# A change to a kernel

A Trainium2 kernel in raw Bass. Each change is traced through the code before it is run; then its result is given, and at the end why.

## The inputs

From the reference program:

~~~python
D_MODEL = 1024
BATCH = 1
SEQ = 1024
DEPTH = 1
MIX_WIDTH = D_MODEL
HG_HEADS = 4
HG_DK = 128
HG_DV = 128
HG_KEY_WIDTH = HG_HEADS * HG_DK
HG_VAL_WIDTH = HG_HEADS * HG_DV
HG_CHUNK = 64
ATT_HEADS = 8
ATT_KV_HEADS = 2
ATT_GROUP = ATT_HEADS // ATT_KV_HEADS
ATT_HD = 64
ATT_Q_WIDTH = ATT_HEADS * ATT_HD
ATT_KV_WIDTH = ATT_KV_HEADS * ATT_HD
WINDOW = 128
ATT_BLOCK = 128
HG_COLS = 2 * HG_KEY_WIDTH + 2 * HG_VAL_WIDTH
ATT_COLS = ATT_Q_WIDTH + 2 * ATT_KV_WIDTH
IN_COLS = HG_COLS + ATT_COLS
D_FF = 2816
CONV_W = 3
EPS = 1e-6
POOL_WINDOWS = (2, 4, 8, 16)
N_POOL_GROUPS = len(POOL_WINDOWS)
POOL_GROUP_DIM = D_MODEL // 8
POOL_W = N_POOL_GROUPS * POOL_GROUP_DIM
FOX_HEADS = 8
FOX_HEAD_DIM = 64
FOX_W = FOX_HEADS * FOX_HEAD_DIM
Q_BLOCK = 128
OFF_POOL = 0
OFF_Q = OFF_POOL + POOL_W
OFF_K = OFF_Q + FOX_W
OFF_V = OFF_K + FOX_W
OFF_F = OFF_V + FOX_W
OFF_GP = OFF_F + FOX_HEADS
OFF_GF = OFF_GP + D_MODEL
IN_W = OFF_GF + D_MODEL
N_MEM = 256
X_HEADS = 4
def setup_inputs(seed=0):
    out = dict(first_inputs(seed))
    for name, value in second_inputs(seed + 1).items():
        if name != "x":
            out[name + "_2"] = value
    return out
def setup_inputs(seed=0):
    import zlib
    import numpy as np
    out = dict(_drawn_inputs(seed))
    spreads = {}
    factors = {'b_attn': 3.208,
     'hg_norm_w': 4.715,
     'sinks': 8.0,
     'norm_ffn_w': 3.562,
     'conv_b': 4.933,
     'conv_b_2': 8.0}
    for name, (base, spread) in spreads.items():
        noise = np.random.default_rng([zlib.crc32(name.encode()), seed]).standard_normal(out[name].shape)
        drawn = base * np.exp(spread * noise) if base else spread * noise
        out[name] = __import__('jax').numpy.asarray(drawn.astype(out[name].dtype))
    for name, factor in factors.items():
        out[name] = (out[name] * factor).astype(out[name].dtype)
    return out
~~~

## The kernel

This version passes the check below. Parts that the changes do not touch are left out, as marked.

~~~python
from contextlib import ExitStack
import concourse.bass as bass
from concourse import mybir
F32 = mybir.dt.float32
F32R = mybir.dt.float32r
BF16 = mybir.dt.bfloat16
I32 = mybir.dt.int32
U8 = mybir.dt.uint8
ALU = mybir.AluOpType
ACT = mybir.ActivationFunctionType
AX = mybir.AxisListType
P = 128
T = 1024
D = 1024
KT = D // P
# ... lines 16 to 20 left out
MEM = 256
EPS = 1e-6
NEG = -1e30
HG = 4
# ... lines 25 to 34 left out
PCOL = {}
for _t, _rows in enumerate(PARAM_ROWS):
# ... lines 37 to 43 left out
def weight_segments(a):
# ... lines 45 to 52 left out
    return {
# ... lines 54 to 60 left out
        "in1_a2": (1, [(2, cols(w_in, 2048 + CH, 0))]),
# ... lines 62 to 80 left out
def segment_bases(segments):
    used, out = [0, 0, 0], {}
    for name, (iters, chunks) in segments.items():
        out[name] = list(used)
        for slot, _ in chunks:
            used[slot] += iters
    return out
def program(nc, a, out):
    segments = weight_segments(a)
    bases = segment_bases(segments)
    def use(name, pos, i):
        slot = segments[name][1][pos][0]
        assert [s for s, _ in segments[name][1]].count(slot) == 1
# ... lines 94 to 102 left out
    with ExitStack() as ctx:
        def sb(name, shape, dt=F32):
# ... lines 105 to 114 left out
        UH, UHf = two_names("UH", [P, KT, T])
        UL, ULf = two_names("UL", [P, KT, T])
# ... lines 117 to 143 left out
        PS = ctx.enter_context(nc.psum_tensor("PS", [P, 8, HALF], F32))
# ... lines 145 to 148 left out
        def half(h):
            return slice(h * HALF, (h + 1) * HALF)
        def pc(name, j=0):
            t, at, _ = PCOL[name]
            return prm[:, t, at + j:at + j + 1]
        xres = dram("xres", (D, T))
        zq1 = dram("zq1", (HG * P, T))
        zf1 = dram("zf1", (HG * P, T))
        zg1 = dram("zg1", (HG * P, T))
# ... lines 158 to 166 left out
        mk = dram("mk", (512, MEM))
# ... lines 168 to 191 left out
        class Stage:
# ... lines 193 to 197 left out
            def count(self, what, total):
                return counter(f"{type(self).__name__.lower()}_{what}", total)
# ... lines 200 to 212 left out
        def half_tiles(pe, H, L, fs, k, n_k, h, banks, full=None):
            for f in fs:
                for j, (w, u) in enumerate(((H, UH), (H, UL), (L, UH))):
# ... lines 216 to 228 left out
        class Enter(Stage):
# ... lines 230 to 249 left out
            def keep(self, act, h):
# ... lines 251 to 255 left out
                for j, t in enumerate((aHf, aLf)):
# ... lines 257 to 259 left out
            def bank(self, h, k):
                return 4 + k % 4 if h == 0 else (5, 7, 1, 3, 5, 7, 5, 7)[k]
            def scalar(self, act):
                prow = PR.rearrange("p (t n) -> p t n", t=4)
                act.wait_ge(consts_ready, 1)
                for t, names in enumerate(PARAM_ROWS):
                    for name, n in names:
                        _, at, _ = PCOL[name]
# ... lines 268 to 292 left out
                for h in range(2):
# ... lines 294 to 302 left out
                    for k in range(KT):
                        act.wait_ge(*self.x_full(KT * h + k + 1))
                        act.activation(UH[:, k, half(h)], PS[:, self.bank(h, k), :], ACT.Copy, scale=pc("norm_mix_w", k))\
# ... lines 306 to 325 left out
            def scaled_tiles(self, pe, h, ks):
                for k in ks:
# ... lines 328 to 332 left out
                    for b in range(4):
                        tr = pe.transpose(PS[:, self.bank(h, k), b * P:(b + 1) * P], XN[:, 4 * h + b, k * P:(k + 1) * P], ident[:])
# ... lines 335 to 353 left out
            def vector(self, dve):
# ... lines 355 to 370 left out
                def low(h):
                    for k in range(KT):
                        dve.wait_ge(*self.hi[h](k + 1))
                        dve.scalar_tensor_tensor(out=UL[:, k, half(h)], in0=PS[:, self.bank(h, k), :], scalar=pc("norm_mix_w", k),
                                                 in1=UH[:, k, half(h)].bitcast(F32), op0=ALU.mult, op1=ALU.subtract).then_inc(self.lo[h].sem, 1)
# ... lines 376 to 387 left out
                _, at, _ = PCOL["lb_logits"]
# ... lines 389 to 403 left out
        class HalfNorm:
            def __init__(self, phases, banks, y=None, residual=None, store=False, on_tensor=(), kept=False):
# ... lines 406 to 408 left out
                kinds = [kind for kind, _ in phases]
# ... lines 410 to 480 left out
            def join_weights(self, dve):
                (t, at, n), (t2, at2, _) = (PCOL[name] for _, name in self.phases)
# ... lines 483 to 551 left out
            def high(self, act, h, ks):
                for k in ks:
                    act.wait_ge(*self.u_ready[h](self.u0 + k + 1))
                    act.activation(UH[:, k, half(h)], self.weighted_input(h, k), ACT.Copy).then_inc(self.hi[h].sem, 1)
            def high_weighted(self, act, h, ks):
                for k in ks:
                    act.wait_ge(*self.xn[h](k + 1))
                    act.activation(UH[:, k, half(h)], XT[:, k, half(h)], ACT.Copy, scale=pc(self.phases[-1][1], k)).then_inc(self.hi[h].sem, 1)
            def low_weighted(self, dve, h, ks):
                for k in ks:
                    dve.wait_ge(*self.hi[h](k + 1))
                    dve.scalar_tensor_tensor(out=UL[:, k, half(h)], in0=XT[:, k, half(h)], scalar=pc(self.phases[-1][1], k),
                                             in1=UH[:, k, half(h)].bitcast(F32), op0=ALU.mult, op1=ALU.subtract).then_inc(self.lo[h].sem, 1)
            def low(self, dve, h, k):
                dve.wait_ge(*self.hi[h](k + 1))
                dve.tensor_tensor(UL[:, k, half(h)], self.weighted_input(h, k), UH[:, k, half(h)].bitcast(F32),
# ... lines 568 to 582 left out
        class Join(Stage):
# ... lines 584 to 587 left out
            def setup(self):
                self.full, self.free = self.count("full", 2 * KT), self.count("free", 2 * KT)
                self.res = [self.count(f"res{h}", 16) for h in range(2)]
                for h, seg in enumerate(self.segs):
                    for pos in range(2):
                        release(seg, pos, self.full, h * KT + 2 * pos + 2, 4)
            def tile(self, pe, n):
# ... lines 595 to 600 left out
                if n == 0:
                    pe.wait_ge(*first.lo(1))
                    pe.wait_ge(*first.o_lo(HG - 1))
# ... lines 604 to 606 left out
                H, L = weights(slot, KT)
                for k in range(KT):
                    half_tiles(pe, H, L, (f,), k, KT, h, {f: n % 4}, self.full)
# ... lines 610 to 644 left out
        class FFN(Stage):
# ... lines 646 to 735 left out
            def product_input(self, p, k):
                h0, h1 = half(0), half(1)
                if p == 1:
                    return UH[:, k, h1], UL[:, k, h1]
                if p == 2:
                    return UH[:, 4 + k, h1], UL[:, 4 + k, h1]
                if p == 4:
                    return UH[:, 4 + k, h0], UL[:, 4 + k, h0]
                if p == 5:
                    return aH[:, k // 2, half(k % 2)], aL[:, k // 2, half(k % 2)]
                if p == 6:
                    return UL[:, k, h0], XTr[:, k, h1]
                if p == 7:
                    return UH[:, k, h0], XTr[:, k, h0]
# ... lines 750 to 762 left out
            def taps(self, g, f, col0):
                def col(name, base):
                    t, at, _ = PCOL[name]
# ... lines 766 to 770 left out
            def head(self, pe):
                for h in range(2):
                    for slot, full in ((0, self.g_full), (1, self.u_full)):
# ... lines 774 to 777 left out
                        H, L = weights(slot, KT)
                        for k in range(KT):
# ... lines 780 to 782 left out
                            half_tiles(pe, H, L, (0, 1), k, KT, h, (4 * slot + h, 4 * slot + 2 + h), full if h else self.head_half if slot else None)
            def product_of(self, pe, c, p):
# ... lines 785 to 800 left out
                H, L = self.operand(WH, c, j), self.operand(WL, c, j)
                for k in range(4):
                    uh, ul = self.product_input(p, k)
                    for i, (w, u) in enumerate(((H, uh), (H, ul), (L, uh))):
                        mm = pe.matmul(PS[:, 4 * which + self.BLOCK[p], :], w[:, k, :], u, start=(p in (1, 2, 5) and k == 0 and i == 0), stop=(k == 3 and i == 2), skip_group_check=True)
                mm.then_inc(self.m_full.sem, 1)
            def part(self, pe, n, m):
                slot = self.SLOTS[n % 3]
                H, L = weights(slot, 2)
                ah, al = self.ring(UH, aH, n), self.ring(UL, aL, n)
                for k in range(2):
                    for j, (w, u) in enumerate(((H, ah), (H, al), (L, ah))):
# ... lines 813 to 819 left out
            def parts(self, pe, n, ms):
# ... lines 821 to 823 left out
                for m in ms:
# ... lines 825 to 828 left out
                    mm = self.part(pe, n, m)
# ... lines 830 to 833 left out
            def last_parts(self, pe):
# ... lines 835 to 838 left out
                for m in range(KT):
                    self.part(pe, n, m)
                    self.part(pe, n + 1, m).then_inc(self.y_full.sem, 1)
# ... lines 842 to 880 left out
            def scalar(self, act):
# ... lines 882 to 900 left out
                def gate_tap(g, f):
                    _, _, w2, b = self.taps(g, f, 0)
# ... lines 903 to 909 left out
                def up_taps(g):
                    if not self.second:
                        return
                    for f in self.halves(g):
                        _, _, w2, b = self.taps(g, f, 22)
# ... lines 915 to 918 left out
                def ring_high(n):
                    act.wait_ge(*self.loaded(n))
                    act.activation(self.ring(UH, aH, n), self.ring(ULf, aLf, n), ACT.Copy).then_inc(self.a_hi.sem, 1)
# ... lines 922 to 936 left out
                input_high(1, UL[:, 0:4, half(0)], XT[:, 0:4, half(1)])
                input_high(2, UH[:, 0:4, half(0)], XT[:, 0:4, half(0)])
# ... lines 939 to 999 left out
            def vector(self, dve):
# ... lines 1001 to 1042 left out
                def gate(g, f):
                    w0, w1, _, _ = self.taps(g, f, 0)
                    older(self.g[f], self.tokens_of(0, f), w0, w1, self.tap, self.at(g, f), self.c1, self.c2)
                def up_conv(g, f):
                    w0, w1, _, _ = self.taps(g, f, 22)
# ... lines 1048 to 1059 left out
                def ring_low(n):
                    dve.wait_ge(*self.a_hi(n + 1))
                    dve.tensor_tensor(self.ring(UL, aL, n), self.ring(ULf, aLf, n), self.ring(UH, aH, n).bitcast(F32), ALU.subtract).then_inc(self.a_low.sem, 1)
# ... lines 1063 to 1088 left out
                input_low(1, XTr[:, lo4, h1], XT[:, lo4, h1], UL[:, lo4, h0])
                combine(0, 11)
                input_low(2, XTr[:, lo4, h0], XT[:, lo4, h0], UH[:, lo4, h0])
# ... lines 1092 to 1110 left out
                for g in range(2, FG):
                    c, more = 2 * g - 2, g + 1 < FG
                    for part in range(2):
                        d = c + part
                        combine(d, 21)
                        combine(d, 22)
                        (up if part else gate)(g, 1)
                        if part and not more:
# ... lines 1119 to 1122 left out
                        elif part:
                            ring_low(1)
                        (up if part else gate)(g, 0)
# ... lines 1126 to 1288 left out
                        pool.wait_ge(*self.product(2 * self.GROUPS - 2, 4))
                    elif n < 3:
                        pool.wait_ge(*self.product(2 * self.GROUPS - 1, 4 if slot else 3))
                    else:
                        pool.wait_ge(*self.chunk_done(n - 3))
                    for j in range(5):
                        if j < 4:
                            cols = slice(j * HALF, (j + 1) * HALF)
                            pool.tensor_copy(wh[slot][:, cols], raw[n % 2][:, cols]).then_inc(self.rows_hi.sem, 1)
                        if j:
                            cols = slice((j - 1) * HALF, j * HALF)
                            pool.wait_ge(*self.rows_hi(4 * n + j))
                            ins = pool.tensor_tensor(wl[slot][:, cols], raw[n % 2][:, cols], wh[slot][:, cols].bitcast(F32), ALU.subtract)
                    ins.then_inc(self.rows_ready.sem, 1)
                for c in range(2 * self.GROUPS):
                    units(c)
                for n in range(self.CHUNKS):
                    rows(n)
            def held(self):
                return {self.SLOTS[n % 3]: self.chunk_done(n) for n in range(self.CHUNKS - 3, self.CHUNKS)}
        class First(Stage):
            follows = True
            CHUNKS = (("v", 0, "in1_v_mk", 0), ("mk", 0, "in1_v_mk", 1), ("mk", 1, "mem", 0), ("mv", 0, "mem", 1), ("mv", 1, "mem_g", 0),
                      ("g", 0, "mem_g", 1), ("f", 1, "in1_fq2", 0), ("q", 1, "in1_fq2", 1), ("v", 1, "in1_vg2", 0), ("g", 1, "in1_vg2", 1),
                      ("a", 0, "in1_a_kv", 0), ("kv", 0, "in1_a_kv", 1), ("a", 1, "in1_a2", 0))
            AHEAD = 8
            STEPS = 9
            HEADS_AT = (9, 11, 13)
            def __init__(self, name, enter):
                self.enter = enter
                super().__init__(name)
            @staticmethod
            def parts(what):
# ... lines 1322 to 1328 stand in the diff
                self.n = n
                self.h_full, self.h_done = c("project_full", 4), c("project_z_done", 4)
                self.q_full, self.q_done = c("projecttokens_full", n), c("projecttokens_free", n)
                self.zst = [c(f"project_z_stored{j}", 16 * uses) for j, uses in enumerate((2, 2, 11, 10))]
                release("in1_fq", 0, self.h_full, 2, 0)
                release("in1_fq", 1, self.h_full, 4, 0)
                at = 0
                for what, _, seg, pos in self.CHUNKS:
                    at += self.parts(what)
                    release(seg, pos, self.q_full, at, 0)
                self.m_full, self.m_hi, self.m_lo = c("half_acc1", KT), c("half_hi0", KT), c("half_lo0", KT)
                per_head = {"f_loaded": 16, "q_loaded": 16, "v_loaded": 16, "g_loaded": 16, "fk": 2, "scan": 8, "dd": 14, "ex": 7, "mr": 7, "pl": 8, "pr": 8, "e0": 2}
                def s(what):
                    return c("hgrn_" + what, HG * per_head.get(what, 1))
                self.f_loaded, self.q_loaded, self.v_loaded, self.g_loaded = s("f_loaded"), s("q_loaded"), s("v_loaded"), s("g_loaded")
                self.fk, self.lnf, self.scan = s("fk"), s("lnf"), s("scan")
                self.dd, self.ex, self.mr, self.pl, self.pr = s("dd"), s("ex"), s("mr"), s("pl"), s("pr")
                self.e0, self.q0, self.de, self.ke, self.ee = s("e0"), s("q0"), s("de"), s("ke"), s("ee")
                self.tk, self.kc, self.kv, self.st, self.oo = s("tk"), s("kc"), s("kv"), s("st"), s("oo")
                self.vt, self.vc = s("vt"), s("vc")
                self.sq, self.ss, self.l2, self.r2, self.n1, self.n2, self.hi, self.lo = (
                    s(x) for x in ("sq", "ss", "l2", "r2", "n1", "n2", "hi", "lo"))
                self.o_stored, self.o_loaded = s("o_stored"), s("o_loaded")
                def x(j):
                    return XTf[:, j * T:(j + 1) * T]
                self.q, self.v, self.b, self.k, self.KE, self.KET, self.o = (x(j) for j in range(7))
                self.v_odd = self.v.rearrange("p (c a n) -> p c a n", a=2, n=P)[:, :, 1, :]
                self.vt_bank = PS[:, 6, :].rearrange("p (c n) -> p c n", n=P)
                self.E = [x(7), sc(T, T)]
                self.M = [sc(5 * T, T), sc(2 * T, T)]
                self.ST, self.Q0, self.S = sc(0, T), sc(3 * T, T), sc(4 * T, T)
                self.F = self.E[1]
# ... lines 1361 to 1374 left out
                self.vz = aLf[:, 1, :]
                self.vz_done = self.q_done(36)
                self.wP = [self.E[1], self.M[1], self.ST]
                self.wPT = [[sc((3 + j) * T + i * HALF, HALF) for i in range(2)] for j in range(2)]
            def lower(self, l):
                return self.M[l % 2][:, 0:HALF]
            def upper(self, l):
                return self.M[l % 2][:, HALF:T]
            def first_tiles(self, pe):
                for h in range(2):
                    for pos in range(2):
                        if h == 0:
                            pe.wait_ge(w_ready[pos], use("in1_fq", pos, 0) + 2)
                        H, L = weights(pos, KT)
                        for k in range(KT):
                            if pos == 0:
                                pe.wait_ge(*self.enter.lo[h](max(k + 1, 4) if h else k + 1))
                            half_tiles(pe, H, L, (0, 1), k, KT, h, (4 * pos + h, 4 * pos + 2 + h), self.h_full if h else None)
                            if h == 0:
                                self.enter.between(pe, pos, k)
            def products(self, pe):
                n = 0
                for what, _, seg, pos in self.CHUNKS:
                    slot = segments[seg][1][pos][0]
                    pe.wait_ge(w_ready[slot], use(seg, pos, 0) + 2)
                    H, L = weights(slot, KT)
                    for part in range(self.parts(what)):
                        pe.wait_ge(*(self.q_done(n - 1) if n >= 2 else self.h_done(1)))
                        bank = PS[:, n % 2, :]
                        tokens, u = (), (UH, UL)
                        if what == "v":
                            tokens = (2 * part, 2 * part + 1)
                        elif what == "mv":
                            tokens, u = (0, 1), UM
                            pe.wait_ge(*self.m_lo(KT))
                        if what == "mk":
                            pe.wait_ge(*self.m_lo(KT))
                            for f in range(2):
                                for k in range(KT):
                                    for j, (w, x) in enumerate(((H, UM[0]), (H, UM[1]), (L, UM[0]))):
                                        mm = pe.matmul(bank[:, f * MEM:(f + 1) * MEM], w[:, k, f * P:(f + 1) * P], x[:, k, :],
                                                       start=(k == 0 and j == 0), stop=(k == KT - 1 and j == 2))
                        elif not tokens:
                            f, h = part // 2, part % 2
                            for k in range(KT):
                                for j, (w, x) in enumerate(((H, UH), (H, UL), (L, UH))):
                                    mm = pe.matmul(bank, w[:, k, f * P:(f + 1) * P], x[:, k, half(h)],
                                                   start=(k == 0 and j == 0), stop=(k == KT - 1 and j == 2))
                        for y, t in enumerate(tokens):
                            out = bank[:, y * CH:(y + 1) * CH]
                            for k in range(KT):
                                for j, (w, x) in enumerate(((H, u[0]), (L, u[0]), (H, u[1]))):
                                    mm = pe.matmul(out, x[:, k, t * P:(t + 1) * P], w[:, k, :],
                                                   start=(k == 0 and j == 0), stop=(k == KT - 1 and j == 2))
                        mm.then_inc(self.q_full.sem, 1)
                        n += 1
                        yield
            def memory_tiles(self, pe):
                pe.wait_ge(*self.enter.by_dve(6))
                for k in range(KT):
                    if k in (0, 2, 4):
                        pe.wait_ge(*self.h_done(k // 2 + 2))
                    if k >= 6:
                        pe.wait_ge(*self.m_lo(k - 5))
                    for b in range(2):
                        tr = pe.transpose(self.memory_tile(k)[:, b * P:(b + 1) * P], MN[:, b, k * P:(k + 1) * P], ident[:])
                    tr.then_inc(self.m_full.sem, 1)
            def memory_tile(self, k):
                return PS[:, 2 + k % 6, 0:MEM]
            def sums(self, pe, h):
                pe.wait_ge(*self.sq(h + 1))
                pe.wait_ge(*self.kc(h + 1))
                if h == HG - 1:
# ... lines 1448 to 1451 left out
            def head_step(self, pe, h, p):
# ... lines 1453 to 1466 left out
                    pe.wait_ge(*self.mr(h * LEVELS + (l + 1)))
                    if l >= 2:
                        pe.wait_ge(*self.pr(h * 8 + l))
                    for i in range(NBLK // 2):
                        mm = pe.matmul(c(self.level[l % 2], i), c(self.lower(l), i), c(self.upper(l), i), start=True, stop=True)
                    mm.then_inc(self.pl.sem, 1)
                if p == 1 and h:
                    pe.wait_ge(*self.pr(h * 8 + 1))
                    self.sums(pe, h - 1)
                if p == 3:
                    pe.wait_ge(*self.ke(h + 1))
                    pe.wait_ge(*(self.l2(h) if h else self.pr(1)))
                    for n in range(NBLK):
                        mm = pe.transpose(c(pair(1), n), c(self.KE, n), ident[:])
                    mm.then_inc(self.tk.sem, 1)
                if p == 4:
                    pe.wait_ge(*self.v_loaded(h * 16 + 16))
                    if h:
                        pe.wait_ge(*self.n1(h))
                    pe.matmul(self.vt_bank, turned_ident, self.v_odd, start=True, stop=True).then_inc(self.vt.sem, 1)
                if p == 6:
                    pe.wait_ge(*self.kc(h + 1))
                    pe.wait_ge(*self.vc(h + 1))
                    for n in range(NBLK):
                        mm = pe.matmul(c(pair(3), n), c(self.KET, n), c(self.v, n), start=True, stop=True)
                    mm.then_inc(self.kv.sem, 1)
                if p == 8:
                    pe.wait_ge(*self.pr(h * 8 + 8))
                    pe.wait_ge(*self.st(h * 7 + 7))
                    pe.wait_ge(*self.q0(h + 1))
                    for n in range(NBLK):
                        mm = pe.matmul(c(pair(3), n), c(self.v, n), c(self.ST, n), start=True, stop=n == 0)
# ... lines 1499 to 1505 stand in the diff
                return (0, 1) if b == 0 else (b - 1, 2)
            def turn_values(self, pe):
                pe.wait_ge(*self.vz_done)
                pe.wait_ge(*self.kc(HG))
                for n in range(NBLK):
                    mm = pe.transpose(pair(1)[:, n * P:(n + 1) * P], self.vz[:, n * P:(n + 1) * P], ident[:])
                mm.then_inc(self.wV_turned.sem, 1)
            def window(self, pe, products):
                def scores(u):
                    g, b = u // 8, u % 8
                    k0, nk = self.window_keys(b)
                    if b == 0:
                        pe.wait_ge(*self.w_loaded[g](64))
                    if u == 0:
                        pe.wait_ge(*self.pr(HG * 8))
                    elif u <= self.SPREAD:
                        pe.wait_ge(*self.mx(u))
                    elif u == self.SPREAD + 1:
                        pe.wait_ge(*self.q_done(self.n))
                    else:
                        pe.wait_ge(*self.mx(u - 1))
                    for i in range(4):
                        r, t = i // 2, i % 2
                        rows = slice(r * 64, (r + 1) * 64)
                        mm = pe.matmul(self.scores_at(u)[:, i * CH:i * CH + nk * P], self.wQ[2 * g + t][rows, b * P:(b + 1) * P],
                                       self.wK[g][rows, k0 * P:(k0 + nk) * P], start=True, stop=True)
                    mm.then_inc(self.s_full.sem, 1)
                def turn(u):
                    k0, nk = self.window_keys(u % 8)
                    pe.wait_ge(*self.p_ready(2 * u + 2))
                    pe.wait_ge(*(self.pt_done(u) if u >= 1 else self.l2(HG)))
                    for j in range(nk):
                        for i in range(4):
                            tr = pe.transpose(PS[:, 2 + j, i * P:(i + 1) * P], self.wP[u % 3][:, i * CH + j * P:i * CH + (j + 1) * P], ident[:])
                    tr.then_inc(self.pt_full.sem, 1)
                def values(u):
                    g, b = u // 8, u % 8
                    k0, nk = self.window_keys(b)
                    pe.wait_ge(*self.pt_done(u + 1))
                    if u == 0:
                        pe.wait_ge(*self.wV_ready(1))
                    pe.wait_ge(*(self.wo_lo(u - 1) if u >= 2 else self.n1(HG)))
                    for r in range(2):
                        for j in range(nk):
                            mm = pe.matmul(PS[r * 64:(r + 1) * 64, 6 + u % 2, 0:CH], self.wV[:, (k0 + j) * P + g * 64:(k0 + j) * P + (g + 1) * 64],
                                           self.wPT[u % 2][j][:, r * CH:(r + 1) * CH], start=j == 0, stop=j == nk - 1)
                    mm.then_inc(self.wo_full.sem, 1)
                for t in range(16 + 3):
                    if t < 16:
                        scores(t)
                    if t == 0:
                        self.sums(pe, HG - 1)
                    if 0 <= t - 2 < 16:
                        turn(t - 2)
                    if 0 <= t - 3 < 16:
                        values(t - 3)
                    if t < self.SPREAD:
                        next(products)
                    if t >= 16:
                        self.then.tile(pe, t - 16)
            def tensor(self, pe):
                self.first_tiles(pe)
                products = self.products(pe)
                for n in range(self.AHEAD):
                    next(products)
                    if n == 1:
                        self.memory_tiles(pe)
                for h in range(HG):
                    for p in range(self.STEPS):
                        self.head_step(pe, h, p)
                        if p in self.beside(h):
                            next(products)
                        if h == HG - 1 and p == 6:
                            self.turn_values(pe)
                self.window(pe, products)
            def scalar(self, act):
                uses, stored = [0] * 4, {}
                battn = PCOL["b_attn"][1]
                def store(j, dst, z, name):
                    act.dma_start(dst, z).then_inc(self.zst[j].sem, 16)
                    uses[j] += 16
                    stored[name] = self.zst[j](uses[j])
                for j, (z, func, scale) in enumerate(((zf1, ACT.Sigmoid, 1.0), (zf1, ACT.Sigmoid, 1.0), (zq1, ACT.Copy, HG_SCALE), (zq1, ACT.Copy, HG_SCALE))):
                    if j == 0:
                        act.wait_ge(*self.enter.stored[0](16))
                    act.wait_ge(*self.h_full(j + 1))
                    act.activation(sc(j * T, T), pair(j), func, scale=scale).then_inc(self.h_done.sem, 1)
                    act.wait_ge(*self.h_done(j + 1))
                    store(j, z[(j % 2) * P:(j % 2 + 1) * P, :], sc(j * T, T), "ffqq"[j] + str(j % 2))
                def evacuations():
                    n, tile = 0, 0
                    for what, i, seg, pos in self.CHUNKS:
                        for part in range(self.parts(what)):
                            if n < self.AHEAD:
# ... lines 1600 to 1603 left out
                            first = part % 2 == 0
                            if first and uses[j]:
                                act.wait_ge(*self.zst[j](uses[j]))
                            if what == "a" and i == 1 and part == 2:
                                act.wait_ge(*self.wV_turned(1))
                            act.wait_ge(*self.q_full(n + 1))
                            o, ps = z[:, half(part % 2)], PS[:, n % 2, :]
                            f = 2 * i + part // 2
# ... lines 1612 to 1619 left out
                            elif what == "kv":
                                e = act.activation(o, ps, ACT.Identity, bias=pc("b_attn", 4 + part // 2))
# ... lines 1622 to 1625 left out
                            if what in ("mk", "mv") or not first:
# ... lines 1627 to 1631 left out
                                elif what == "v":
                                    store(j, vt[:, 2 * part - 2:2 * part + 2, i * CH:(i + 1) * CH], z.rearrange("p (t n) -> p t n", t=4), f"v{i}{part // 2}")
                                elif what == "mk":
                                    store(j, mk[i * CH:(i + 1) * CH, :].rearrange("(f p) n -> p f n", p=P), o.rearrange("p (f n) -> p f n", f=2), "mk")
                                elif what == "mv":
                                    store(j, mv[:, i * CH:(i + 1) * CH].rearrange("(t p) n -> p t n", p=P), o.rearrange("p (t n) -> p t n", t=2), "mv")
                                elif part == 1:
                                    store(j, ak1[:, :], z, "k")
                                tile += 1
                            yield
# ... lines 1642 to 1655 left out
                for n in range(self.AHEAD):
# ... lines 1657 to 1671 left out
                    next(evacuated)
# ... lines 1673 to 1685 left out
                def head_step(h, p):
# ... lines 1687 to 1700 left out
                    if p == 1:
                        decay(1)
                        if h + 1 < HG:
# ... lines 1704 to 1716 left out
                    if p == 5:
# ... lines 1718 to 1721 left out
                        if h == HG - 1:
# ... lines 1723 to 1729 left out
                    if p == 7 and h + 1 < HG:
# ... lines 1731 to 1733 left out
                    if h == HG - 1:
                        if p == 6:
                            load_queries(0)
                        if p == 7:
                            act.wait_ge(*self.kv(HG))
                            load_keys(1)
                        if p == 8:
                            act.wait_ge(*self.mr(HG * LEVELS))
                            act.wait_ge(*self.q0(HG))
# ... lines 1743 to 1749 left out
                for h in range(HG):
                    for p in range(self.STEPS):
                        head_step(h, p)
                        if p == 8 and h + 1 < HG:
                            logarithm(h + 1)
                        if p - 1 in self.beside(h):
                            next(evacuated)
                last = HG - 1
# ... lines 1758 to 1762 left out
                    act.activation(self.columns(2, u), self.columns(2, u), ACT.Exp).then_inc(self.es.sem, 1)
                    for i in range(4):
                        x = self.wP[u % 3][:, i * CH:i * CH + nk * P]
                        e = act.activation(x, x, ACT.Exp, bias=nm[:, i:i + 1], scale=0.125, accum_out=den[:, i:i + 1])
                    e.then_inc(self.e_done.sem, 1)
                def turned(u):
                    n = self.window_keys(u % 8)[1] * HALF
                    act.wait_ge(*self.pt_full(u + 1))
                    if u == 1:
                        act.wait_ge(*self.n1(HG))
                    if u >= 2:
                        act.wait_ge(*self.wo_full(u - 1))
                    act.activation(sc((3 + u % 2) * T, n), pair(1)[:, 0:n], ACT.Copy).then_inc(self.pt_done.sem, 1)
                def high(u):
                    g, b = u // 8, u % 8
                    act.wait_ge(*self.wo_full(u + 1))
                    act.activation(UH[:, 4 + 2 * g:6 + 2 * g, b * P:(b + 1) * P], PS[:, 6 + u % 2, 0:CH].rearrange("p (t n) -> p t n", t=2),
                                   ACT.Copy).then_inc(self.wo_hi.sem, 1)
                for t in range(16 + 4):
                    if 0 <= t - 4 < 16:
                        high(t - 4)
                    if 0 <= t - 2 < 16:
                        turned(t - 2)
                    if t < 16:
                        probs(t)
                    if t in self.HEADS_AT:
                        h = self.HEADS_AT.index(t)
                        act.wait_ge(*self.o_loaded(16))
                        act.activation(UH[:, h, :], ULf[:, h, :], ACT.Copy).then_inc(self.o_hi.sem, 1)
                    if t == 1:
                        root(last)
                    if t == 4:
                        act.wait_ge(*self.n2(HG))
                        act.activation(UH[:, last, :], self.o, ACT.Copy).then_inc(self.hi.sem, 1)
                    if t == 0:
                        log_of_sums(last)
                    if t < self.SPREAD:
                        next(evacuated)
                    if t == self.SPREAD:
                        load_queries(2)
                        load_queries(3)
                        act.wait_ge(*self.o_stored(16 * last))
                        act.dma_start(ULf[:, 0:last, :], o1.rearrange("(k p) t -> p k t", p=P)).then_inc(self.o_loaded.sem, 16)
            def columns(self, what, u):
                return sm[:, what * 8 + (u % 2) * 4:what * 8 + (u % 2) * 4 + 4]
            def vector(self, dve):
                for k in range(KT):
                    dve.wait_ge(*self.m_hi(k + 1))
                    dve.scalar_tensor_tensor(out=UM[1][:, k, :], in0=self.memory_tile(k), scalar=pc("mem_g_2", k), in1=UM[0][:, k, :].bitcast(F32),
                                             op0=ALU.mult, op1=ALU.subtract).then_inc(self.m_lo.sem, 1)
                def halves(t, m):
                    v = t.rearrange("p (n h m) -> p n h m", h=2, m=m)
                    return v[:, :, 0, :], v[:, :, 1, :]
                def evens(t):
                    return t.rearrange("p (n t) -> p n t", n=NBLK)[:, 0::2, :]
                def odds(t):
                    return t.rearrange("p (n t) -> p n t", n=NBLK)[:, 1::2, :]
                def normed(h):
                    dve.wait_ge(*self.r2(h + 1))
                    dve.scalar_tensor_tensor(out=self.o, in0=pair(3), scalar=pc("hg_norm_w"), in1=self.R,
                                             op0=ALU.mult, op1=ALU.mult).then_inc(self.n1.sem, 1)
                def gated(h):
                    dve.wait_ge(*self.n1(h + 1))
                    dve.wait_ge(*self.g_loaded(h * 16 + 16))
                    dve.tensor_tensor(self.o, self.o, self.g, ALU.mult).then_inc(self.n2.sem, 1)
                def head_step(h, p):
                    def exponents(l):
                        m = 64 >> l
                        b0, b1 = halves(self.b, m)
                        e0, e1 = halves(self.E[l % 2], m)
                        ref = b0[:, :, m - 1:m].to_broadcast([P, T // (2 * m), m])
                        if l >= 2:
                            dve.wait_ge(*self.mr(h * LEVELS + (l - 1)))
                        dve.tensor_tensor(e0, ref, b0, ALU.subtract).then_inc(self.dd.sem, 1)
                        dve.tensor_tensor(e1, b1, ref, ALU.subtract).then_inc(self.dd.sem, 1)
                    def decayed(l):
                        m = 64 >> l
                        _, e1 = halves(self.E[l % 2], m)
                        _, q1 = halves(self.q, m)
# ... lines 1842 to 1915 left out
                for h in range(HG):
# ... lines 1917 to 1952 left out
                def low(u):
                    g, b = u // 8, u % 8
                    dve.wait_ge(*self.wo_hi(u + 1))
                    t = UL[:, 4 + 2 * g:6 + 2 * g, b * P:(b + 1) * P]
                    dve.tensor_tensor(t, PS[:, 6 + u % 2, 0:CH].rearrange("p (t n) -> p t n", t=2),
                                      UH[:, 4 + 2 * g:6 + 2 * g, b * P:(b + 1) * P].bitcast(F32), ALU.subtract).then_inc(self.wo_lo.sem, 1)
                last = HG - 1
                for t in range(16 + 4):
# ... lines 1961 to 1968 left out
                    if t == 5:
                        dve.wait_ge(*self.hi(1))
                        dve.tensor_tensor(UL[:, last, :], self.o, UH[:, last, :].bitcast(F32), ALU.subtract).then_inc(self.lo.sem, 1)
                    if 0 <= t - 4 < 16:
                        low(t - 4)
                    if t - 1 in self.HEADS_AT:
                        h = self.HEADS_AT.index(t - 1)
                        dve.wait_ge(*self.o_hi(h + 1))
                        dve.tensor_tensor(UL[:, h, :], ULf[:, h, :], UH[:, h, :].bitcast(F32), ALU.subtract).then_inc(self.o_lo.sem, 1)
        class Second(Stage):
# ... lines 1979 to 1987 left out
            def setup(self):
# ... lines 1989 to 1993 left out
                self.zst = [c(f"project_z_stored{j}", 16 * uses) for j, uses in enumerate((2 + 16, 2 + 16, 2, 2))]
# ... lines 1995 to 1997 left out
                for n, (seg, pos) in enumerate((("in2_q", 0), ("in2_q", 1), ("in2_k", 0), ("in2_k", 1), ("in2_v", 0), ("in2_v", 1))):
                    release(seg, pos, self.q_full, 2 + 4 * n + 4, 0)
                for n, (seg, pos) in enumerate(self.GATES):
# ... lines 2001 to 2045 left out
            def head(self, pe):
                norm = self.norm
                for h in range(2):
                    for pos in range(2):
# ... lines 2050 to 2052 left out
                        H, L = weights(slot, KT)
                        for k in range(KT):
                            if pos == 0:
                                pe.wait_ge(*norm.lo[h](k + 1))
                            half_tiles(pe, H, L, (0, 1), k, KT, h, (4 * pos + h, 4 * pos + 2 + h), self.p_full if h else None)
                            norm.between(pe, h, pos, k)
            def quantum(self, pe, n):
# ... lines 2060 to 2065 left out
                bank = PS[:, n % 2, :]
                chunk, part = (n - 2) // 4, (n - 2) % 4
                seg, pos = ("in2_f", 0) if n < 2 else (("in2_q", "in2_k", "in2_v")[chunk // 2], chunk % 2)
                slot = segments[seg][1][pos][0]
                if n == 0 or n >= 2 and part == 0:
                    pe.wait_ge(w_ready[slot], use(seg, pos, 0) + 2)
                if n < 2:
                    H, L = (t[slot][:, 0:T].rearrange("p (k n) -> p k n", k=KT) for t in (wh, wl))
                    for k in range(KT):
                        half_tiles(pe, H, L, (0,), k, KT, n, {0: n % 2}, self.q_full)
                    return
                H, L = weights(slot, KT)
                if seg != "in2_v":
                    f, h = part // 2, part % 2
                    for k in range(KT):
                        half_tiles(pe, H, L, (f,), k, KT, h, {f: n % 2}, self.q_full)
                    return
                for y in range(2):
                    t = 2 * part + y
                    for k in range(KT):
                        for j, (w, u) in enumerate(((H, UH), (L, UH), (H, UL))):
                            mm = pe.matmul(bank[:, y * CH:(y + 1) * CH], u[:, k, t * P:(t + 1) * P], w[:, k, :],
# ... lines 2088 to 2098 left out
            def gate(self, pe, q, ks):
# ... lines 2100 to 2102 left out
                bank = 7 if q == 1 else 4
# ... lines 2104 to 2107 left out
                H, L = weights(slot, KT)
                for k in ks:
                    half_tiles(pe, H, L, (f,), k, KT, h, {f: bank}, self.g_full)
# ... lines 2111 to 2181 left out
            def scalar(self, act):
# ... lines 2183 to 2190 left out
                for n, (func, src, kw) in enumerate(((ACT.Abs, x, {}), (ACT.Exp, t, {"scale": -1.0}), (ACT.Ln, t, {"bias": ones[0:8, 0:1]}))):
# ... lines 2192 to 2200 left out
                for n in range(24):
# ... lines 2202 to 2215 left out
                    else:
                        chunk, part = (n - 16) // 4, (n - 16) % 4
# ... lines 2218 to 2226 left out
                        act.activation(self.V[part // 2][:, 2 * (part % 2):2 * (part % 2) + 2, chunk * CH:(chunk + 1) * CH],
# ... lines 2228 to 2297 left out
                for j, t in enumerate((aHf, aLf)):
                    act.dma_start(t[:], o2[j * CH:(j + 1) * CH, :].rearrange("(k p) t -> p k t", p=P)).then_inc(self.turned_loaded[1 + j].sem, 16)
            def high(self, act, gs):
                for g in gs:
                    act.activation(UH[:, g, :], XTf[:, g * T:(g + 1) * T], ACT.Copy).then_inc(self.hi.sem, 1)
# ... lines 2303 to 2308 left out
            def vector(self, dve):
# ... lines 2310 to 2372 left out
                for t in range(self.UNITS + 2):
# ... lines 2374 to 2379 left out
                    for g in range(4 if t == self.UNITS else 0):
                        dve.wait_ge(*self.hi(g + 1))
                        dve.tensor_tensor(UL[:, g, :], XTf[:, g * T:(g + 1) * T], UH[:, g, :].bitcast(F32), ALU.subtract).then_inc(self.lo.sem, 1)
        class Branches(Stage):
# ... lines 2384 to 2394 left out
            def tile(self, pe, n):
# ... lines 2396 to 2408 left out
                H, L = weights(slot, 4)
                for k in range(4):
                    if n in (0, 4):
                        pe.wait_ge(*self.second.lo(n + k + 1))
                    for j, (w, u) in enumerate(((H, UH), (H, UL), (L, UH))):
# ... lines 2414 to 2429 left out
            def scalar(self, act):
# ... lines 2431 to 2435 left out
                def high(k):
                    if k % 2 == 0:
                        act.wait_ge(*second.turned_loaded[1 + k // 2](16))
                    act.activation(UH[:, 4 + k, :], (aHf, aLf)[k // 2][:, k % 2, :], ACT.Copy).then_inc(second.hi.sem, 1)
# ... lines 2440 to 2451 left out
            def vector(self, dve):
                second = self.second
                def low(k):
                    dve.wait_ge(*second.hi(4 + k + 1))
                    dve.tensor_tensor(UL[:, 4 + k, :], (aHf, aLf)[k // 2][:, k % 2, :], UH[:, 4 + k, :].bitcast(F32), ALU.subtract).then_inc(second.lo.sem, 1)
# ... lines 2457 to 2472 left out
        class Chain(Stage):
# ... lines 2474 to 2478 left out
            def setup(self):
# ... lines 2480 to 2489 left out
                for h, seg in enumerate(("mix_a", "mix_b")):
# ... lines 2491 to 2513 left out
            def mix_tiles(self, pe):
                norm = self.mixed
                def part(n, ks):
# ... lines 2517 to 2522 left out
                    H, L = weights(pos, KT)
                    for k in ks:
                        if t == 0:
                            pe.wait_ge(*self.m_lo[h](k + 1))
                        half_tiles(pe, H, L, (f,), k, KT, h, {f: n % 4}, self.mix_full)
                        if (n, k) == (KT, 3):
                            norm.add_up(pe, 0, 0)
                for ks in (range(4), range(4, KT)):
                    for n in range(2):
                        part(n, ks)
                for n in range(2, 2 * KT):
                    part(n, range(KT))
            def query_tile(self, pe, h, j, ks=range(KT)):
# ... lines 2536 to 2540 left out
                H, L = weights(pos, KT)
                for k in ks:
                    if j == 0:
                        pe.wait_ge(*norm.lo[h](k + 1))
                    half_tiles(pe, H, L, (f,), k, KT, h, {f: n % 2}, self.xq_full)
# ... lines 2546 to 2582 left out
            def out_tile(self, pe, n, ks=range(4)):
# ... lines 2584 to 2599 left out
                H, L = weights(pos, 4)
                for k in ks:
                    if t < 4:
                        pe.wait_ge(*self.o_lo(4 * h + k + 1))
                    half_tiles(pe, H, L, (f,), k, 4, h, {f: self.xo_bank(n)}, self.xo_full)
# ... lines 2605 to 2653 left out
            def high_input(self, act, h, ks):
                for k in ks:
                    act.wait_ge(*self.branches.full(12 if k < 4 else 16))
                    act.wait_ge(*self.branches.used(k + 1))
                    act.activation(UH[:, k, half(h)], XT[:, k, half(h)], ACT.Copy).then_inc(self.m_hi[h].sem, 1)
            def scalar(self, act):
# ... lines 2660 to 2668 left out
                act.dma_start(wh2f[:, 0:T].rearrange("p (h n) -> p h n", h=4), mk.rearrange("(h p) n -> p h n", p=P)).then_inc(self.kv_loaded.sem, 16)
# ... lines 2670 to 2700 left out
                def high(g):
                    act.wait_ge(*self.o_full(g + 1))
                    act.activation(UH[:, g % 4, half(g // 4)], PS[:, 7, :], ACT.Copy).then_inc(self.o_hi.sem, 1)
# ... lines 2704 to 2753 left out
            def low_input(self, dve, h, ks):
                for k in ks:
                    dve.wait_ge(*self.m_hi[h](k + 1))
                    dve.tensor_tensor(UL[:, k, half(h)], XT[:, k, half(h)], UH[:, k, half(h)].bitcast(F32), ALU.subtract)\
                       .then_inc(self.m_lo[h].sem, 1)
            def vector(self, dve):
# ... lines 2760 to 2797 left out
                def low(g):
                    dve.wait_ge(*self.o_hi(g + 1))
                    dve.tensor_tensor(UL[:, g % 4, half(g // 4)], PS[:, 7, :], UH[:, g % 4, half(g // 4)].bitcast(F32),
# ... lines 2801 to 2864 left out
        class Closing:
# ... lines 2866 to 2925 left out
            def store(self, sp):
                for b in range(NBLK):
                    for i, at in enumerate((half(0), half(1)) if b == 7 else (slice(0, T),)):
# ... lines 2929 to 2951 left out
        def _(sp):
# ... lines 2953 to 2980 left out
        def _(pool):
# ... lines 2982 to 3023 left out
            for seg, (iters, chunks) in segments.items():
                def body(i, first=False):
                    for pos, (slot, src) in enumerate(chunks):
# ... lines 3027 to 3050 left out
                for pos, (slot, _) in enumerate(chunks):
# ... lines 3052 to 3056 left out
        def run(e, method, own):
            for stage in stages:
                stage.after(e)
                part = {"tensor": stage.tensor, "scalar": stage.scalar, "vector": stage.vector}[method]
                part(e)
                e.drain().then_inc(own, 1)
        @block.tensor
        def _(pe):
            run(pe, "tensor", pe_stage)
        @block.scalar
        def _(act):
            run(act, "scalar", act_stage)
        @block.vector
        def _(dve):
# ... lines 3071 to 3085 left out
~~~

## The check

Each version is built for the chip and then run in the instruction-level simulator with its race detector on. The run must end, and the outputs must be finite and agree with the reference within bounds. A version can fail by a data race, a semaphore race, a deadlock, NaN or inf, wrong values, a read of memory that it has not written, or a refusal by the build. The simulator fills memory that was never written with NaN and refuses most reads of bytes that still belong to an earlier tile.

## Change 1, to the kernel above

~~~diff
--- before.py
+++ after.py
@@ -1322,7 +1322,7 @@
                 return 1 if what in ("mk", "mv") else 4
             @staticmethod
             def beside(h):
-                return range(8) if h < HG - 1 else (0, 1, 2, 3, 5)
+                return range(8) if h < HG - 1 else (0, 1, 2, 3, 5, 7)
             def setup(self):
                 c = counter
                 n = sum(self.parts(what) for what, _, _, _ in self.CHUNKS)
@@ -1499,7 +1499,7 @@
                         if n:
                             mm = pe.matmul(c(pair(3), n), c(self.S, n), c(self.Q0, n), start=False, stop=True)
                     mm.then_inc(self.oo.sem, 1)
-            SPREAD = 3
+            SPREAD = 2
             def scores_at(self, u):
                 return pair(2) if u <= self.SPREAD else pair(2 * (u % 2))
             def window_keys(self, b):
~~~

### Trace

1. Hunk 1: `beside(HG - 1)` gains step 7, so PE issues one more `next(products)` and ACT one more `next(evacuated)` in the last head. Touches banks 0 and 1, `q_full`, `q_done`, UH and UL. Hunk 2: `SPREAD` goes from 3 to 2. Touches `scores_at`, the waits in `scores`, the `next` counts in both window loops, and the trip of `load_queries(2)`, `load_queries(3)` and the ULf load.

2. Quantum count. CHUNKS parts: v 4, mk 1, mk 1, mv 1, mv 1, then eight chunks of 4, total 40. Indices: kv is 32–35, ("a", 1) is 36–39; `vz_done = self.q_done(36)` agrees. Before: 8 + 24 + 5 + 3 = 40. After: 8 + 24 + 6 + 2 = 40. Both generators still run to the end.

3. PE placement. Head 3 starts at n = 32. Steps 0, 1, 2, 3 give 32–35, step 5 gives 36, the new step 7 gives 37. Window trips t = 0, 1 give 38, 39. Before, trips 0, 1, 2 gave 37, 38, 39.

4. ACT placement. `if p - 1 in self.beside(h)` now fires at p = 8 for head 3, which lies inside `range(9)`, so evacuation 37 is issued after `head_step(3, 8)`. Evacuations 38 and 39 follow at t = 0, 1. No evacuation is lost.

5. Can quantum 37 deadlock? It waits `q_done(n - 1)` = `q_done(36)`, which `turn_values` already awaited at p = 6. Evacuation 37 waits `q_full(38)`. The printed waits ahead of it at ACT step 8 are `mr(28)` and `q0(4)`; PE step 8 itself waits `q0(h + 1)`, and level l = 6 needs `mr(28)` before `pr(32)`. Quantum 37 is issued before PE step 8 with its wait met. No cycle appears. Bank 1 last held quantum 35, whose evacuation is what `q_done(36)` counts, so the rewrite is ordered.

6. Evacuation 38 is a, i = 1, part = 2 and waits `wV_turned(1)`, raised by PE at p = 6. That is earlier on the PE queue than quantum 38, so the wait is met.

7. Score banks. `pair(j)` is defined in lines left out; `act.activation(sc(j * T, T), pair(j), ...)` after banks `4 * pos + h`, `4 * pos + 2 + h` shows it is banks 2j, 2j+1. After the change u = 0, 1, 2 use pair(2), u = 3 uses pair(2), u = 4 uses pair(0). Before, u = 0–3 used pair(2) and u = 4 pair(0). The mapping is unchanged; only the waits shift.

8. Score waits. Before: u = 1, 2, 3 wait `mx(u)`, u = 4 waits `q_done(40)`, u = 5 waits `mx(4)`. After: u = 1, 2 wait `mx(u)`, u = 3 takes the branch `u == self.SPREAD + 1` and waits only `q_done(40)`, u = 4 waits `mx(3)`. The pattern `mx(u - 1)` guards a pair last used by u − 2, and `mx(u)` guards one used by u − 1, so `mx(v + 1)` marks unit v's scores as read. The incrementing line is left out; both printed branches give the same reading.

9. Is scores(3) ordered after the reader of scores(2)? Both write banks 4 and 5, so `mx(3)` is required, and scores(3) no longer waits on it. PE order: scores(2), turn(0), scores(3). `q_done(40)` comes from evacuation 39 at ACT t = 1, after probs(1). Quantum 39 precedes scores(2) on PE, so that evacuation depends on nothing of unit 2. turn(0) waits `p_ready(2)` and `l2(HG)`. `p_ready(2 * u + 2)` at u = 0 belongs to unit 0, whose weights sit in `wP[0]`. `l2(4)` matches `log_of_sums(last)` at ACT t = 0. Neither concerns unit 2. The DVE window loop is left out; the printed waits offer no chain from unit 2's reader to scores(3). The scores must be read out of PSUM, since probs works on `wP` in place. The Trainium skill, page "PSUM — Partial Sum Buffer", states that a TensorE write together with another engine's read of one bank and quadrant is a collision that hardware does not arbitrate. Here scores(3) overwrites banks 4–5 with no order against the read of unit 2.

10. scores(4) writes banks 0 and 1 and waits `mx(3)`. It follows scores(3) on PE, which waited `q_done(40)`, so evacuations 38 and 39 are complete. This access is closed.

11. ULf load at t = 2. It overwrites `ULf[:, 0:3, :]`, which quantum 39 reads. ACT waited `q_full(40)` in evacuation 39 at t = 1, so the products are finished before the DMA is issued. The bodies of `load_queries` are left out; they still come directly after the last evacuation's trip, and scores(8) waits `w_loaded[1](64)`.

12. Weighing. Counts balance, no wait cycle shows, and banks 0–1 and ULf stay ordered. The one fault is step 9: with an even SPREAD, unit SPREAD + 1 stays on pair(2) yet loses its `mx(3)` wait. The missing order holds on every schedule and is met at window trip 3, before any output could go wrong. The forecast is a data race on PSUM banks 4–5.

Verdict before the run: it fails with a data race (chance of passing: 6 in 100).

### Result

The version failed with a data race.

~~~text
PsumBankConflict: PSUM bank conflict (core 0): DVE READ(PS) and the earlier PE WRITE(PS) both use PSUM bank 4, partitions 0-31, and nothing orders them: the earlier instruction is PE instruction #1895 and engine DVE is only synchronized with PE instructions through #1889.
Prior Instruction I-5933 :  PE Matmult out=[dt.float32@PS_set+2304:[[4096, 128], [1, 256]]] in=[dt.float32@XTf_49_set+4352:[[8192, 64], [1, 256]], dt.float32@aHf_54_set+1408:[[2048, 64], [1, 128]]] start_tensor_calc=True stop_tensor_calc=True tile_size=(64, 128) tile_position=(0, 0) 
Current Instruction I-21356 : DVE TENSOR_TENSOR_REDUCE_ADD_MAX wait:S[attend_s_full]>=3 out=[dt.float32@SC_set:[[6144, 128], [1, 256]], dt.float32@small_set+24:[[104, 128], [1, 1]]] in=[dt.float32@PS_set+2048:[[4096, 128], [1, 256]], dt.bfloat16@bmask_set:[[384, 128], [1, 256]], -300000000000000000000000000000000000000, 1] isa_opcode=174 verify=True op_name=TENSOR_TENSOR_REDUCE_ADD_MAX rd1_en=True subdim=0 shape=CustomDveShape.TTSS imm2=0.0 row=1 perf_max=0 stateful=False 
~~~

## Trying a fix

Step 9 found it: DVE's unit-2 read (attend_s_full>=3, bank 4) meets PE #1895, a scores(3) matmul, with DVE synchronized only through #1889. SPREAD = 2 took away unit 3's mx(3) wait. Adding it keeps the score banks and the moved quantum.

~~~diff
--- before.py
+++ after.py
@@ -1523,4 +1523,5 @@
                     elif u == self.SPREAD + 1:
                         pe.wait_ge(*self.q_done(self.n))
+                        pe.wait_ge(*self.mx(u))
                     else:
                         pe.wait_ge(*self.mx(u - 1))
~~~

Unit 3 waits both for the last evacuation and for mx(3), the wait it had before the change, at the same place in PE's order. No increment, count or bank mapping changes, and unit 2's scores are already issued, so no cycle appears. The remaining risk is in left-out bodies: load_queries one trip earlier, and evacuation 37 after ACT step 8. Steps 10 and 11 make both look modest. Chance of passing: 88 in 100.

The patched version passed the check.

The pass confirms that unit 3's missing wait was the fault and that the moved quantum and earlier loads hold; it was not run on a chip. The patch cures it, giving up only scores(3) running beside unit 2's read. "Steps 10 and 11 make both look modest": evacuation 37 belongs to steps 4 and 5. Unit 3 still waits `q_done(self.n)`, ahead of unit 4, first on pair(0).

## Why change 1 failed

The deciding rule is the checker's: two engines on one bank and partitions need an order, here even with different columns. The Trainium skill, page "PSUM — Partial Sum Buffer", agrees and states that colliding readers mostly get wrong data, so a chip would be exposed too (not run). Before the change, the branch `u <= self.SPREAD` supplied that order for every unit that came directly after another on pair(2).

The trace in hindsight. Step 9 decided it. Steps 7, 8 and 9 rested on left-out lines: the definition of `pair`, the increment of `mx`, the DVE window loop, and the pairing of `l2(4)` with `log_of_sums(last)`. The message settles that the reader is DVE and that no hidden chain orders it against the write. Step 11 rested on `two_names` aliasing UL and ULf and on the unseen `load_queries`. The first run stopped at the conflict; the patched version, which keeps the moved quantum and the earlier loads, passed, and so bears out the closures of steps 10 and 11.

To carry over. When a constant both picks the PSUM pair and picks the wait branch, tabulate bank and wait for each unit around the switch. The unit that skips the reader's semaphore must land on a pair whose earlier readers are already ordered before it. Here `q_done(self.n)` gives that order only when the unit lands on pair(0), so only for an odd `SPREAD`; for an even one that unit also needs an order after its predecessor's reader, which the added `mx(u)` wait gives.
